# A change to a kernel

A Trainium2 kernel in Tile for eight cores. Each change is traced through the code before it is run; then its result is given, and at the end why.

## The inputs

From the reference program:

~~~python
D_MODEL = 2048
BATCH = 1
SEQ = 512
DEPTH = 1
GRID_W = 64
MIX_WIDTH = D_MODEL
CONV_WIDTH = MIX_WIDTH // 2
NA_HEADS = 16
NA_HEAD_DIM = (MIX_WIDTH - CONV_WIDTH) // NA_HEADS
NA_WIDTH = NA_HEADS * NA_HEAD_DIM
CONV_KERNEL = 31
WIN_ROWS_MAX = 8
WIN_COLS = 16
D_FF = 4 * D_MODEL
IN_COLS = 2 * CONV_WIDTH + 3 * NA_WIDTH
RMS_EPS = 1e-6
LN_EPS = 1e-5
NEG_INF = -1e30
kernel_name = "hybrid_conv_natten_encoder"
_drawn_inputs = setup_float32
def setup_float32(seed: int = 0) -> dict:
    key = jax.random.key(0)
    ks = jax.random.split(key, 16)
    f32 = jnp.float32
    x = jax.random.normal(ks[0], (BATCH, SEQ, D_MODEL), f32)
    w_in = jax.random.normal(ks[1], (DEPTH, D_MODEL, IN_COLS), f32) * D_MODEL ** -0.5
    w_dw = jax.random.normal(ks[2], (DEPTH, CONV_KERNEL, CONV_WIDTH), f32) * CONV_KERNEL ** -0.5
    b_dw = jax.random.normal(ks[3], (DEPTH, CONV_WIDTH), f32) * 0.01
    conv_ln_g = 1.0 + 0.05 * jax.random.normal(ks[4], (DEPTH, CONV_WIDTH), f32)
    conv_ln_b = 0.01 * jax.random.normal(ks[5], (DEPTH, CONV_WIDTH), f32)
    rpb = 0.02 * jax.random.normal(ks[6], (DEPTH, NA_HEADS, 2 * WIN_ROWS_MAX - 1, 2 * WIN_COLS - 1), f32)
    w_out = jax.random.normal(ks[7], (DEPTH, MIX_WIDTH, D_MODEL), f32) * MIX_WIDTH ** -0.5
    w_up = jax.random.normal(ks[8], (DEPTH, D_MODEL, D_FF), f32) * D_MODEL ** -0.5
    w_down = jax.random.normal(ks[9], (DEPTH, D_FF, D_MODEL), f32) * D_FF ** -0.5
    pre_mix_g = 1.0 + 0.05 * jax.random.normal(ks[10], (DEPTH, D_MODEL), f32)
    post_mix_g = 1.0 + 0.05 * jax.random.normal(ks[11], (DEPTH, D_MODEL), f32)
    pre_mlp_g = 1.0 + 0.05 * jax.random.normal(ks[12], (DEPTH, D_MODEL), f32)
    post_mlp_g = 1.0 + 0.05 * jax.random.normal(ks[13], (DEPTH, D_MODEL), f32)
    return {"x": x, "w_in": w_in, "w_dw": w_dw, "b_dw": b_dw, "conv_ln_g": conv_ln_g,
            "conv_ln_b": conv_ln_b, "rpb": rpb, "w_out": w_out, "w_up": w_up, "w_down": w_down,
            "pre_mix_g": pre_mix_g, "post_mix_g": post_mix_g, "pre_mlp_g": pre_mlp_g,
            "post_mlp_g": post_mlp_g}
def setup_float32(seed=0):
    import zlib
    import numpy as np
    out = dict(_drawn_inputs(seed))
    spreads = {}
    factors = {'b_dw': 4.321, 'conv_ln_b': 7.182, 'rpb': 8.0}
    for name, (base, spread) in spreads.items():
        noise = np.random.default_rng([zlib.crc32(name.encode()), seed]).standard_normal(out[name].shape)
        drawn = base * np.exp(spread * noise) if base else spread * noise
        out[name] = __import__('jax').numpy.asarray(drawn.astype(out[name].dtype))
    for name, factor in factors.items():
        out[name] = (out[name] * factor).astype(out[name].dtype)
    return out
def setup_inputs():
    return {k: jnp.asarray(v).astype(jnp.bfloat16) for k, v in setup_float32(0).items()}
~~~

## The kernel

This version passes the check below.

~~~python
from contextlib import ExitStack
from concourse import mybir
import concourse.bass as bass
from concourse.masks import make_identity
AX = ("core_a", "core_b", "hbm")
BF = mybir.dt.bfloat16
F32 = mybir.dt.float32
ALU = mybir.AluOpType
ACTF = mybir.ActivationFunctionType
AXX = mybir.AxisListType.X
GROUPS = [list(range(8))]
NEG = -1.0e30
def input_shard_spec():
    return {
        "x": (None, AX, None),
        "w_out": (None, None, AX),
        "post_mix_g": (None, AX),
        "pre_mlp_g": (None, AX),
        "w_up": (None, None, AX),
        "w_down": (None, AX, None),
        "w_dw": (None, None, AX),
        "b_dw": (None, AX),
        "rpb": (None, AX, None, None),
    }
def kernel(tc, ins, outs):
    nc = tc.nc
    ins = {k: v[:] for k, v in ins.items()}
    out = outs[0]
    x, w_in, w_out = ins["x"][0], ins["w_in"][0], ins["w_out"][0]
    w_up, w_down = ins["w_up"][0], ins["w_down"][0]
    SYNC = mybir.DependencyInfo(mybir.DependencyClass.Sync, mybir.DependencyReason.DATA)
    ET = mybir.EngineType
    with (
        tc.tile_pool(name="sb", bufs=1) as sb,
        tc.tile_pool(name="wk", bufs=2) as wk,
        tc.tile_pool(name="ps", bufs=1, space=bass.MemoryType.PSUM) as ps,
        tc.tile_pool(name="dr", bufs=1, space=bass.MemoryType.DRAM) as dr,
        ExitStack() as stack,
    ):
        stack.enter_context(tc.manual_schedule(engines={ET.PE, ET.DVE, ET.Activation, ET.Pool, ET.SP}))
        hist = []
        def after(inst, *deps):
            for d in deps:
                tc.add_manual_dep(inst.ins, d.ins.name, SYNC, reason="order")
            return inst
        def load(dst, src, depth=5, dep=None):
            d = nc.sync.dma_start(dst, src)
            if len(hist) >= depth:
                after(d, hist[-depth])
            if dep is not None:
                after(d, dep)
            hist.append(d)
            return d
        def bank(i, shape, dt, name):
            return ps.tile(shape, dt, tag=f"b{i}", name=name)
        def bc(ap, shape, axis):
            return ap.unsqueeze(axis).broadcast_to(shape)
        def opened(stream, outs_, n):
            return tc.collective(replica_groups=GROUPS, shared_outs=outs_, sems=n, stream=stream)
        def send(cc, i, dst, src, **kw):
            inc = cc.remote_dma_broadcast_einops(dst, src, remote_sem=cc.sems[i], **kw)
            cc.wait_inc(cc.sems[i], inc, acquire=[dst])
        def gather(dst, src, stream, repeat="R p f -> S p R f", **kw):
            with tc.collective(replica_groups=GROUPS, shared_outs=[dst], sems=1, stream=stream) as cc:
                inc = cc.remote_dma_broadcast_einops(dst, src, remote_sem=cc.sems[0], **(({"repeat": repeat} if repeat else {}) | kw))
                cc.wait_inc(cc.sems[0], inc, acquire=[dst])
        xo = sb.tile([64, 2048], BF, name="xo", tag="xo")
        nc.sync.dma_start(xo[:, 0:1024], x[:, 0:1024])
        pva = sb.tile([16, 128], BF, name="pva")
        nc.scalar.dma_start(pva[:], ins["pre_mix_g"].rearrange("o (k p) -> (o k) p", p=128))
        nc.scalar.dma_start(xo[:, 1024:2048], x[:, 1024:2048])
        wo = sb.tile([128, 16, 256], BF, name="wo", tag="w0")
        wo_v = w_out.rearrange("(k p) c -> p k c", p=128)
        nc.gpsimd.dma_start(wo[:, 4:8, :], wo_v[:, 4:8, :])
        pid = nc.sync.partition_id()
        win = sb.tile([128, 16, 5, 128], BF, name="win", tag="B")
        win_v = w_in.rearrange("(k p) (s c) -> p k s c", p=128, s=5)
        def load_win(k0, k1, s, **kw):
            return load(win[:, k0:k1, s, :], win_v[:, k0:k1, s, bass.ds(pid * 128, 128)], **kw)
        load_win(0, 4, 1)
        load_win(0, 4, 0)
        wl1 = load_win(4, 8, 1)
        pv = sb.tile([52, 128], BF, name="pv")
        nc.sync.dma_start(pv[16:18, :], ins["pre_mlp_g"].rearrange("o (k p) -> (o k) p", p=128))
        nc.sync.dma_start(pv[18:20, :], ins["post_mix_g"].rearrange("o (k p) -> (o k) p", p=128))
        zpad = sb.tile([1, 32], BF, name="zpad")
        nc.vector.memset(zpad[:], 0.0)
        junk = sb.tile([128, 512], BF, name="junk", tag="junk")
        nc.vector.memset(junk[:], 0.0)
        ident = sb.tile([128, 128], BF, name="ident")
        make_identity(nc, ident[:])
        nc.gpsimd.dma_start(pv[20:51, :], ins["w_dw"][0])
        nc.gpsimd.dma_start(pv[51:52, :], ins["b_dw"])
        nc.gpsimd.dma_start(pv[0:8, :], ins["conv_ln_g"].rearrange("o (k p) -> (o k) p", p=128))
        nc.gpsimd.dma_start(pv[8:16, :], ins["conv_ln_b"].rearrange("o (k p) -> (o k) p", p=128))
        rpbd = dr.tile([960], BF, name="rpbd")
        nc.scalar.dma_start(rpbd[0:8].unsqueeze(0), zpad[:, 0:8])
        nc.scalar.dma_start(rpbd[938:960].unsqueeze(0), zpad[:, 8:30])
        nc.scalar.dma_start(rpbd[8:938], ins["rpb"].flatten())
        ones_f = sb.tile([128, 128], F32, name="ones_f")
        nc.vector.memset(ones_f[:], 1.0)
        ones_b = sb.tile([8, 128], BF, name="ones_b")
        nc.vector.memset(ones_b[:], 1.0)
        eps6 = sb.tile([128, 1], F32, name="eps6")
        nc.vector.memset(eps6[:], 1e-6)
        onesm = sb.tile([128, 128], BF, name="onesm")
        nc.vector.memset(onesm[:], 1.0 / 1024)
        onesd = sb.tile([128, 1], BF, name="onesd")
        nc.vector.memset(onesd[:], 1.0 / 2048)
        nc.scalar.preload_act_table_set("natural_log_exp_and_others")
        warm = bank(6, [128, 512], F32, "warm")
        def warmup(n):
            for _ in range(n):
                nc.tensor.matmul(warm[:], junk[:, 0:128], junk[:], start=True, stop=True)
        warmup(5)
        gpp = bank(2, [128, 16], BF, "gpp")
        nc.tensor.transpose(gpp[:], pva[:], ident[0:16, 0:16])
        g_pre = sb.tile([128, 16], F32, name="g_pre")
        nc.vector.tensor_copy(g_pre[:], gpp[:])
        xop = [bank(b, [128, 4, 64], BF, f"xop{p}") for p, b in enumerate((5, 0, 1, 7))]
        xgo = sb.tile([128, 16, 64], BF, name="xgo")
        xg = [sb.tile([128, 8, 4, 64], BF, name=f"xg{p}", tag=f"C{p}") for p in range(4)]
        rb = sb.tile([128, 512], F32, name="rb", tag="rb")
        rrow = sb.tile([8, 64], F32, name="rrow")
        xcol = sb.tile([128, 8, 128], BF, name="xcol")
        U = sb.tile([128, 2, 8, 64], BF, name="U")
        rcg = [sb.tile([128, 8, 4, 64], BF, name=f"rcg{i}", tag=f"P{i}") for i in range(2)]
        yag = [sb.tile([128, 8, 256], BF, name=f"yag{i}", tag=f"P{2 + i}") for i in range(2)]
        mall = [sb.tile([8, 256], BF, name=f"mall{i}") for i in range(2)]
        hr = [[sb.tile([128, 8, 256], BF, name=f"hr{i}{m}", tag=f"E{2 * i + m}") for m in range(2)] for i in range(2)]
        x1 = sb.tile([128, 8, 128], BF, name="x1")
        yblk = ExitStack()
        ycc = yblk.enter_context(opened("y", [t_[:] for t_ in xg] + [rrow[:], xcol[:], U[:, 0, :, :]]
                                        + [t_[:] for t_ in rcg + yag + mall + hr[0] + hr[1]] + [x1[:]], 18))
        xcc = ycc
        def send_x(p, *deps):
            sl = slice(4 * p, 4 * p + 4)
            ev = nc.vector.tensor_tensor(out=xgo[:, sl, :], in0=xop[p][:],
                                         in1=bc(g_pre[:, sl], [128, 4, 64], 2), op=ALU.mult)
            after(ev, *deps)
            send(xcc, 13 + p, xg[p][:].rearrange("p r k n -> p r (k n)"), xgo[:, sl, :].rearrange("p k n -> p (k n)"),
                 repeat="R p f -> S p R f")
            return ev
        for p in range(4):
            for m in range(4 * p, 4 * p + 4):
                nc.tensor.transpose(xop[p][:, m % 4, :], xo[:, 128 * m : 128 * m + 128], ident[0:64, 0:64])
            if p < 2:
                sx = send_x(p)
            if p == 0:
                wl2 = load_win(4, 8, 0, dep=sx)
        warmup(6)
        ss = sb.tile([64, 4], F32, name="ss")
        sqj = sb.tile([64, 1024], BF, name="sqj", tag="bm0")
        nc.scalar.activation(sqj[:], xo[:, 0:1024], ACTF.Square, accum_out=ss[:, 0:1])
        nc.scalar.activation(sqj[:], xo[:, 1024:2048], ACTF.Square, accum_out=ss[:, 1:2])
        nc.vector.tensor_tensor(out=ss[:, 2:3], in0=ss[:, 0:1], in1=ss[:, 1:2], op=ALU.add)
        rdg = sb.tile([64, 64], F32, name="rdg")
        nc.vector.tensor_scalar(out=rdg[:], in0=ident[0:64, 0:64], scalar1=ss[:, 2:3], scalar2=None, op0=ALU.mult)
        xT = sb.tile([128, 16, 64], BF, name="xT")
        for p in range(4):
            nc.scalar.copy(xT[:, 4 * p : 4 * p + 4, :], xop[p][:])
        Lr = sb.tile([128, 2, 257], BF, name="Lr")
        base = rpbd[:]
        flip = sb.tile([128, 128], BF, name="flip")
        nc.gpsimd.memset(flip[:], 0.0)
        nc.gpsimd.affine_select(out=flip[:], in_=flip[:], compare_op=ALU.not_equal, fill=1.0,
                                base=-127, pattern=[[1, 128]], channel_multiplier=1)
        msk = sb.tile([128, 3, 32], F32, name="msk")
        nc.gpsimd.memset(msk[:], 0.0)
        def keep(ap, n, step, base_, mult):
            nc.gpsimd.affine_select(out=ap, in_=ap, compare_op=ALU.is_ge, fill=NEG, base=base_,
                                    pattern=[[step, n]], channel_multiplier=mult)
        keep(msk[:, 0, :], 32, 8, 71, -1)
        keep(msk[:, 0, 16:32], 16, -8, 8 * (7 - 16), 1)
        keep(msk[:, 1, :], 32, 8, 7, -1)
        keep(msk[:, 1, :], 32, -8, 8 * 15, 1)
        keep(msk[:, 2, 0:16], 16, 8, 8 * (-16) + 71, -1)
        keep(msk[:, 2, 16:32], 16, -8, 8 * 7, 1)
        for h in range(2):
            nc.gpsimd.dma_start(
                Lr[:, h, :],
                bass.AP(base.tensor, base.offset + h * 465, [[1, 16], [31, 8], [1, 257]]),
            )
        pvp = bank(2, [128, 52], BF, "pvp")
        nc.tensor.transpose(pvp[:], pv[:], ident[0:52, 0:52])
        pvt = sb.tile([128, 52], F32, name="pvt")
        nc.vector.tensor_copy(pvt[:], pvp[:])
        g_mlp, g_post, wdw_t, bdw_t = pvt[:, 16:18], pvt[:, 18:20], pvt[:, 20:51], pvt[:, 51:52]
        wdh = sb.tile([128, 31], F32, name="wdh")
        nc.vector.tensor_scalar(out=wdh[:], in0=wdw_t, scalar1=0.5, scalar2=None, op0=ALU.mult)
        i32 = sb.tile([128, 32], BF, name="i32")
        nc.vector.tensor_copy(i32[:], ident[:, 0:32])
        for b in range(1, 4):
            nc.vector.tensor_tensor(out=i32[:], in0=i32[:], in1=ident[:, 32 * b : 32 * b + 32], op=ALU.add)
        dg = sb.tile([128, 31, 32], BF, name="dg")
        up = sb.tile([128, 544], BF, name="up")
        nc.gpsimd.memset(up[:], 0.0)
        nc.gpsimd.tensor_tensor(
            out=dg[:], in0=i32[:].unsqueeze(1).broadcast_to([128, 31, 32]),
            in1=wdh[:].unsqueeze(2).broadcast_to([128, 31, 32]), op=ALU.mult)
        rbo = sb.tile([1, 64], F32, name="rbo")
        acc = {s: bank(b, [128, 512], F32, f"acc{s}") for s, b in ((1, 2), (0, 3))}
        def proj(s, ks):
            for k in ks:
                nc.tensor.matmul(acc[s][:].rearrange("p (r n) -> p r n", r=8), win[:, k, s, :],
                                 xg[k // 4][:, :, k % 4, :], start=k == 0, stop=k == 15)
        proj(1, range(0, 4))
        rbp = bank(6, [1, 64], F32, "rbp")
        nc.tensor.matmul(rbp[:], ones_f[0:64, 0:1], rdg[:], start=True, stop=True)
        proj(0, range(0, 4))
        sx = send_x(2, wl1)
        for s in (1, 0):
            load_win(8, 12, s, dep=sx)
        nc.vector.tensor_copy(rbo[:], rbp[:])
        send(xcc, 17, rrow[:], rbo[:], repeat="R p f -> S (R p) f")
        sx = send_x(3, wl2)
        for s in (1, 0):
            load_win(12, 16, s, dep=sx)
        for s in (2, 3, 4):
            for q in range(4):
                load_win(4 * q, 4 * q + 4, s)
        proj(1, range(4, 8))
        proj(0, range(4, 8))
        send(ycc, 0, xcol[:], xT[:].rearrange("p (s m) n -> p s (m n)", m=2), rearrange="R P S F -> S P R F")
        r8 = sb.tile([8, 64], F32, name="r8")
        nc.scalar.activation(r8[:], rrow[:], ACTF.Ln, scale=1.0 / 2048, bias=eps6[0:8, :])
        nc.scalar.activation(r8[:], r8[:], ACTF.Exp, scale=-0.5)
        nc.scalar.preload_act_table_set("exp_and_others")
        r8h = sb.tile([8, 2, 64], BF, name="r8h")
        nc.vector.tensor_copy(r8h[:, 0, :], r8[:])
        nc.vector.tensor_tensor(out=r8h[:, 1, :], in0=r8[:], in1=r8h[:, 0, :], op=ALU.subtract)
        rd8 = sb.tile([8, 2, 8, 64], BF, name="rd8", tag="gsc")
        for z in range(2):
            nc.vector.tensor_tensor(out=rd8[:, z], in0=bc(r8h[:, z, :], [8, 8, 64], 1), in1=bc(ident[0:8, 0:8], [8, 8, 64], 2),
                                    op=ALU.mult)
        proj(1, range(8, 12))
        proj(0, range(8, 12))
        rbP = bank(6, [128, 512], F32, "rbP")
        for z in range(2):
            nc.tensor.matmul(rbP[:], ones_b[:], rd8[:, z].rearrange("p r n -> p (r n)"), start=z == 0, stop=z == 1)
        nc.scalar.copy(rb[:], rbP[:])
        Lps = bank(1, [128, 2, 249], F32, "Lps")
        nc.tensor.matmul(Lps[:], flip[:], Lr[:, :, 0:249], start=True, stop=True)
        Lf = sb.tile([128, 2, 264], F32, name="Lf", tag="Lf")
        nc.gpsimd.memset(Lf[:], 0.0)
        nc.vector.tensor_copy(Lf[:, :, 0:249], Lps[:])
        bm = [sb.tile([128, 3, 256], F32, name=f"bm{h}", tag=f"bm{h}") for h in range(2)]
        for h in range(2):
            for kind, shift in ((0, 8), (1, 0), (2, -8)):
                lo = max(0, -shift)
                hi = min(32, 32 - shift)
                dst = bm[h][:, kind, :].rearrange("p (c r) -> p c r", r=8)
                lf = Lf[:, h, 0:248].rearrange("p (r c) -> p c r", c=31)
                n_main = min(hi, 31 - shift)
                nc.gpsimd.tensor_tensor(
                    out=dst[:, lo:n_main, :],
                    in0=lf[:, lo + shift : n_main + shift, :],
                    in1=msk[:, kind, lo:n_main].unsqueeze(2).broadcast_to([128, n_main - lo, 8]),
                    op=ALU.add,
                )
                if n_main < hi:
                    lf1 = Lf[:, h, 1:249].rearrange("p (r c) -> p c r", c=31)
                    nc.gpsimd.tensor_tensor(
                        out=dst[:, n_main:hi, :],
                        in0=lf1[:, n_main + shift - 1 : hi + shift - 1, :],
                        in1=msk[:, kind, n_main:hi].unsqueeze(2).broadcast_to([128, hi - n_main, 8]),
                        op=ALU.add,
                    )
                if lo > 0:
                    nc.gpsimd.memset(dst[:, 0:lo, :], NEG)
                if hi < 32:
                    nc.gpsimd.memset(dst[:, hi:32, :], NEG)
        lnh = sb.tile([128, 16], F32, name="lnh")
        nc.gpsimd.tensor_scalar(out=lnh[:], in0=pvt[:, 0:16], scalar1=0.5, scalar2=None, op0=ALU.mult)
        xg2 = sb.tile([128, 2, 8, 64], BF, name="xg2")
        xcv = xcol[:].rearrange("p r (m n) -> p m r n", m=2)
        for m in range(2):
            nc.gpsimd.tensor_scalar(out=xg2[:, m], in0=xcv[:, m], scalar1=g_mlp[:, m : m + 1], scalar2=None, op0=ALU.mult)
        g12 = sb.tile([128, 2], F32, name="g12")
        nc.gpsimd.tensor_tensor(out=g12[:], in0=g_mlp, in1=g_post, op=ALU.mult)
        i16 = sb.tile([128, 16], BF, name="i16")
        nc.gpsimd.tensor_copy(i16[:], ident[:, 0:16])
        for b in range(1, 8):
            nc.gpsimd.tensor_tensor(out=i16[:], in0=i16[:], in1=ident[:, 16 * b : 16 * b + 16], op=ALU.add)
        proj(1, range(12, 16))
        proj(0, range(12, 16))
        gsc = sb.tile([128, 512], F32, name="gsc", tag="gsc")
        nc.vector.tensor_tensor(out=gsc[:], in0=acc[1][:], in1=rb[:], op=ALU.mult)
        th = sb.tile([128, 512], F32, name="th", tag="th")
        nc.scalar.activation(th[:], gsc[:], ACTF.Tanh, scale=0.5)
        nc.scalar.preload_act_table_set("natural_log_exp_and_others")
        thr = sb.tile([128, 512], F32, name="thr", tag="asc")
        nc.vector.scalar_tensor_tensor(out=thr[:], in0=th[:], scalar=1.0, in1=rb[:], op0=ALU.add, op1=ALU.mult)
        nc.vector.tensor_tensor(out=up[:, 15:527], in0=acc[0][:], in1=thr[:], op=ALU.mult)
        acc[2] = bank(4, [128, 512], F32, "acc2")
        proj(2, range(0, 10))
        cb = [bank(b, [128, 512], F32, f"cb{i}") for i, b in enumerate((0, 1, 7, 3))]
        csl = [wk.tile([128, 512], BF, name="cs", bufs=4) for _ in range(4)]
        for s in range(8):
            for c in range(4):
                j = 4 * s + c
                if j >= 31:
                    continue
                for i in range(4):
                    nc.tensor.matmul(cb[i][32 * c : 32 * c + 32, :], dg[32 * i : 32 * i + 32, j, :],
                                     up[32 * i : 32 * i + 32, j : j + 512], start=s == 0, stop=(j + 4 >= 31),
                                     tile_position=(32 * i, 32 * c))
        for i in (0, 2):
            nc.scalar.copy(csl[i + 1][:], cb[i + 1][:])
            nc.vector.tensor_copy(csl[i][:], cb[i][:])
        proj(2, range(10, 14))
        cv = [bank(b, [128, 256], F32, f"cv{b}") for b in (2, 6)]
        yc = sb.tile([128, 8, 64], BF, name="yc")
        for i in (1, 0, 3, 2):
            for z in range(2):
                nc.tensor.matmul(cv[z][32 * i : 32 * i + 32, :], i32[:], csl[i][:, 256 * z : 256 * z + 256],
                                 start=True, stop=True)
        nc.vector.tensor_scalar(out=yc[:, 0:4, :].rearrange("p s n -> p (s n)"), in0=cv[0][:], scalar1=bdw_t, scalar2=None,
                                op0=ALU.add)
        nc.scalar.activation(yc[:, 4:8, :].rearrange("p s n -> p (s n)"), cv[1][:], ACTF.Identity, bias=bdw_t)
        send(ycc, 1, U[:, 0, :, :], yc[:], rearrange="R P S F -> S P R F")
        proj(2, range(14, 16))
        qkv = {}
        def evac(s):
            qkv[s] = sb.tile([128, 512], BF, name=f"qkv{s}")
            cr = lambda a: a.rearrange("p (r c) -> p r c", r=8)
            nc.vector.tensor_tensor(out=qkv[s][:].rearrange("p (c r) -> p r c", r=8), in0=cr(acc[s][:]), in1=cr(rb[:]),
                                    op=ALU.mult)
        evac(2)
        acc[3] = bank(5, [128, 512], F32, "acc3")
        u = U[:, 0, :, :]
        nc.scalar.activation(U[:, 1, 0:4, :], u[:, 0:4, :], ACTF.Square)
        nc.vector.tensor_tensor(out=U[:, 1, 4:8, :], in0=u[:, 4:8, :], in1=u[:, 4:8, :], op=ALU.mult)
        proj(3, range(0, 8))
        st = bank(0, [128, 2, 64], F32, "st")
        for R in range(8):
            nc.tensor.matmul(st[:], onesm[:], U[:, :, R, :], start=R == 0, stop=R == 7)
        proj(3, range(8, 16))
        m2s = sb.tile([128, 64], F32, name="m2s")
        nc.scalar.activation(m2s[:], st[:, 0, :], ACTF.Square)
        var = sb.tile([128, 64], F32, name="var")
        nc.vector.tensor_tensor(out=var[:], in0=st[:, 1, :], in1=m2s[:], op=ALU.subtract)
        nc.vector.tensor_scalar(out=var[:], in0=var[:], scalar1=0.0, scalar2=1e-5, op0=ALU.max, op1=ALU.add)
        rstd = sb.tile([128, 64], F32, name="rstd")
        nc.scalar.activation(rstd[:], var[:], ACTF.Ln)
        nc.scalar.activation(rstd[:], rstd[:], ACTF.Exp, scale=-0.5)
        nc.scalar.preload_act_table_set("exp_and_others")
        n1 = sb.tile([128, 8, 64], F32, name="n1", tag="gsc")
        hh = sb.tile([128, 8, 64], F32, name="hh", tag="th")
        tt = sb.tile([128, 8, 64], F32, name="tt", tag="asc")
        rc = sb.tile([128, 8, 64], BF, name="rc")
        quarters = (slice(4, 6), slice(6, 8), slice(0, 2), slice(2, 4))
        fl = lambda a: a.rearrange("p a b -> p (a b)")
        def ln_n(q):
            nc.vector.tensor_tensor(out=n1[:, q, :], in0=u[:, q, :], in1=bc(st[:, 0, :], [128, 4, 64], 1), op=ALU.subtract)
            nc.vector.tensor_tensor(out=n1[:, q, :], in0=n1[:, q, :], in1=bc(lnh[:, q], [128, 4, 64], 2), op=ALU.mult)
        def ln_h(q):
            nc.vector.tensor_tensor(out=hh[:, q, :], in0=n1[:, q, :], in1=bc(rstd[:], [128, 2, 64], 1), op=ALU.mult)
            nc.vector.tensor_tensor(out=hh[:, q, :], in0=hh[:, q, :],
                                    in1=bc(lnh[:, 8 + q.start : 8 + q.stop], [128, 2, 64], 2), op=ALU.add)
            nc.scalar.activation(tt[:, q, :], hh[:, q, :], ACTF.Tanh)
        def ln_out(q):
            nc.vector.scalar_tensor_tensor(out=fl(rc[:, q, :]), in0=fl(tt[:, q, :]), scalar=1.0, in1=fl(hh[:, q, :]),
                                           op0=ALU.add, op1=ALU.mult)
        def send_rc(i):
            send(ycc, 2 + i, rcg[i][:].rearrange("p r k n -> p r (k n)"), rc[:, 4 * i : 4 * i + 4, :].rearrange("p k n -> p (k n)"),
                 repeat="R p f -> S p R f")
        ln_n(slice(4, 8))
        ln_n(slice(0, 4))
        ln_h(quarters[0])
        ln_h(quarters[1])
        ln_out(quarters[0])
        ln_out(quarters[1])
        send_rc(1)
        evac(3)
        ln_h(quarters[2])
        ln_h(quarters[3])
        ln_out(quarters[2])
        ln_out(quarters[3])
        send_rc(0)
        nc.scalar.preload_act_table_set("natural_log_exp_and_others")
        for k in (0, 8, 12):
            load(wo[:, k : k + 4, :], wo_v[:, k : k + 4, :])
        wu = sb.tile([128, 16, 1024], BF, name="wu")
        wu_v = w_up.rearrange("(k p) c -> p k c", p=128)
        u_order = [2 * R + m for m in range(2) for R in range(8)]
        for k in u_order:
            load(wu[:, k, :], wu_v[:, k, :], depth=2)
        qT, kT = qkv[2], qkv[3]
        acc[4] = bank(6, [128, 512], F32, "acc4")
        wins = (0, 64, 192, 256)
        kinds = (0, 1, 1, 2)
        vblk = ((0, 1), (4, 5), (5, 6), (2, 3))
        yatt = [sb.tile([128, 8, 32], BF, name=f"yatt{j}") for j in range(2)]
        sc_banks = ((1, 7), (3, 2))
        pT_banks = (0, 5, 0, 5)
        o_banks = (1, 3)
        pn = {}
        spsd = {}
        sxd = {}
        def scores(jp, h):
            sps = bank(sc_banks[jp][h], [128, 2, 256], F32, "sps")
            for jj in range(2):
                j = 2 * jp + jj
                nc.tensor.matmul(sps[:, jj, :], qT[64 * h : 64 * h + 64, 128 * j : 128 * j + 128],
                                 kT[64 * h : 64 * h + 64, wins[j] : wins[j] + 256], start=True, stop=True)
            spsd[jp, h] = sps
        def soft_a(jp, h):
            sps = spsd[jp, h]
            S = wk.tile([128, 2, 256], F32, name="S")
            nmx = wk.tile([128, 2], F32, name="nmx", bufs=4)
            sm = wk.tile([128, 2], F32, name="sm", bufs=4)
            pe = wk.tile([128, 2, 256], BF, name="pe")
            for jj in range(2):
                nc.vector.scalar_tensor_tensor(out=S[:, jj, :], in0=sps[:, jj, :], scalar=0.125,
                                               in1=bm[h][:, kinds[2 * jp + jj], :], op0=ALU.mult, op1=ALU.add)
            nc.vector.tensor_reduce(out=nmx[:], in_=S[:], axis=AXX, op=ALU.max, negate=True)
            for jj in range(2):
                nc.scalar.activation(pe[:, jj, :], S[:, jj, :], ACTF.Exp, bias=nmx[:, jj : jj + 1],
                                     accum_out=sm[:, jj : jj + 1])
            sxd[jp, h] = (pe, sm)
        def soft_b(jp, h):
            pe, sm = sxd[jp, h]
            rs = wk.tile([128, 2], F32, name="rs", bufs=4)
            pnt = wk.tile([128, 2, 256], BF, name="pnt", bufs=4)
            nc.vector.reciprocal(rs[:], sm[:])
            for jj in range(2):
                nc.vector.tensor_scalar(out=pnt[:, jj, :], in0=pe[:, jj, :], scalar1=rs[:, jj : jj + 1],
                                        scalar2=None, op0=ALU.mult)
            pn[jp, h] = pnt
        opsd = {}
        def pv_tile(j):
            jp, jj = j // 2, j % 2
            if jj == 0:
                opsd[jp] = bank(o_banks[jp], [128, 2, 128], F32, "ops")
            ptp = bank(pT_banks[j], [128, 2, 2, 128], BF, "ptp")
            for h in range(2):
                for kb in range(2):
                    nc.tensor.transpose(ptp[:, h, kb, :], pn[jp, h][:, jj, 128 * kb : 128 * kb + 128], ident[:])
            pT = wk.tile([128, 2, 2, 128], BF, name="pT")
            nc.scalar.copy(pT[:], ptp[:])
            return pT
        def pv_mm(j, pT):
            jp, jj = j // 2, j % 2
            ops = opsd[jp]
            for kb in range(2):
                for h in range(2):
                    nc.tensor.matmul(ops[64 * h : 64 * h + 64, jj, :],
                                     vn[:, vblk[j][kb], 64 * h : 64 * h + 64], pT[:, h, kb, :],
                                     start=kb == 0, stop=kb == 1)
        def pv_out(jp):
            nc.vector.tensor_copy(yatt[jp][:].rearrange("p r c -> p c r"),
                                  opsd[jp][:].rearrange("p j (c r) -> p (j c) r", r=8))
            send(ycc, 4 + jp, yag[jp][:], yatt[jp][:].rearrange("p r c -> p (r c)"), repeat="R p f -> S p R f")
        mixP = [bank(b, [128, 2, 256], F32, f"mixP{i}") for i, b in ()]
        k_order = list(range(4, 8)) + list(range(0, 4)) + list(range(8, 16))
        def mixmm(jp, ks):
            for k in ks:
                rhs = yag[jp][:, k - 8, :] if k >= 8 else rcg[k // 4][:, :, k % 4, 32 * jp : 32 * jp + 32]
                for m in range(2):
                    o = mixP[jp][:, m, :]
                    if k < 8:
                        o = o.rearrange("p (r c) -> p r c", r=8)
                    nc.tensor.matmul(o, wo[:, k, 128 * m : 128 * m + 128], rhs, start=(k == k_order[0] and m == 0),
                                     stop=k == k_order[-1], skip_group_check=True)
        scores(0, 0)
        scores(0, 1)
        proj(4, range(0, 4))
        scores(1, 0)
        scores(1, 1)
        proj(4, range(4, 16))
        soft_a(0, 0)
        soft_a(0, 1)
        soft_b(0, 0)
        soft_a(1, 0)
        soft_b(0, 1)
        evac(4)
        vT = qkv[4]
        p0 = pv_tile(0)
        p1 = pv_tile(1)
        vps = bank(4, [128, 7, 128], BF, "vps")
        for i, st_ in enumerate((0, 128, 256, 384, 64, 192, 320)):
            nc.tensor.transpose(vps[:, i, :], vT[:, st_ : st_ + 128], ident[:])
        vn = sb.tile([128, 7, 128], BF, name="vn")
        nc.scalar.copy(vn[:], vps[:])
        mixP.append(bank(6, [128, 2, 256], F32, "mixP0"))
        mixmm(0, k_order[0:8])
        soft_a(1, 1)
        pv_mm(0, p0)
        pv_mm(1, p1)
        pv_out(0)
        soft_b(1, 0)
        soft_b(1, 1)
        p2_ = pv_tile(2)
        p3_ = pv_tile(3)
        mixP.append(bank(4, [128, 2, 256], F32, "mixP1"))
        mixmm(1, k_order[0:4])
        pv_mm(2, p2_)
        pv_mm(3, p3_)
        pv_out(1)
        mixmm(1, k_order[4:8])
        gpm = sb.tile([128, 256], BF, name="gpm")
        gsrc = ins["post_mlp_g"]
        mG, mg1, r1b = {}, {}, {}
        sqd, msd, r1d = {}, {}, {}
        def norm_a(jp):
            sqm = sb.tile([128, 2, 256], BF, name=f"sqm{jp}", tag=f"bm{jp}")
            nc.scalar.activation(sqm[:], mixP[jp][:], ACTF.Square)
            msr = bank(2, [1, 256], F32, "msr")
            for m in range(2):
                nc.tensor.matmul(msr[:], onesd[:], sqm[:, m, :], start=m == 0, stop=m == 1)
            mrow = sb.tile([1, 256], BF, name=f"mrow{jp}")
            nc.vector.tensor_copy(mrow[:], msr[:])
            send(ycc, 6 + jp, mall[jp][:], mrow[:], repeat="R p f -> S (R p) f")
        def norm_g(jp):
            mG[jp] = sb.tile([128, 2, 256], F32, name=f"mG{jp}", tag=("gsc", "asc")[jp])
            nc.vector.tensor_tensor(out=mG[jp][:], in0=mixP[jp][:], in1=bc(g12[:], [128, 2, 256], 2), op=ALU.mult)
            mg1[jp] = sb.tile([128, 2, 256], F32, name=f"mg1{jp}", tag=("th", "Lf")[jp])
            for m in range(2):
                nc.scalar.activation(mg1[jp][:, m, :], mixP[jp][:, m, :], ACTF.Identity, scale=g_post[:, m : m + 1])
        def norm_r(jp):
            r1p = bank(7, [128, 256], F32, "r1p")
            nc.tensor.matmul(r1p[:], ones_b[:], mall[jp][:], start=True, stop=True)
            r1b[jp] = sb.tile([128, 256], F32, name=f"r1b{jp}")
            nc.scalar.activation(r1b[jp][:], r1p[:], ACTF.Ln, bias=eps6[:])
            nc.scalar.activation(r1b[jp][:], r1b[jp][:], ACTF.Exp, scale=-0.5)
        rc_ = lambda a: a.rearrange("p (r c) -> p r c", r=8)
        hdep = []
        def norm_h(jp):
            hT = sb.tile([128, 2, 256], BF, name=f"hT{jp}")
            for m in range(2):
                nc.vector.tensor_tensor(out=mG[jp][:, m, :], in0=mG[jp][:, m, :], in1=r1b[jp][:], op=ALU.mult)
                hp = nc.vector.tensor_tensor(out=rc_(hT[:, m, :]), in0=rc_(mG[jp][:, m, :]),
                                             in1=xg2[:, m, :, 32 * jp : 32 * jp + 32], op=ALU.add)
                send(ycc, 8 + 2 * jp + m, hr[jp][m][:], hT[:, m, :], repeat="R p f -> S p R f")
            hdep.append(hp)
        x1c = sb.tile([128, 8, 128], BF, name="x1c", tag="rb")
        x1cv = x1c[:].rearrange("p r (m n) -> p m r n", m=2)
        def norm_x(jp):
            nc.vector.tensor_tensor(out=mg1[jp][:], in0=mg1[jp][:], in1=bc(r1b[jp][:], [128, 2, 256], 1), op=ALU.mult)
            for m in range(2):
                nc.vector.tensor_tensor(out=x1cv[:, m, :, 32 * jp : 32 * jp + 32], in0=rc_(mg1[jp][:, m, :]),
                                        in1=xcv[:, m, :, 32 * jp : 32 * jp + 32], op=ALU.add)
        mixmm(0, k_order[8:16])
        norm_a(0)
        norm_g(0)
        mixmm(1, k_order[8:16])
        norm_r(0)
        norm_h(0)
        norm_a(1)
        norm_g(1)
        warm2 = bank(0, [128, 512], F32, "warm2")
        for _ in range(6):
            nc.tensor.matmul(warm2[:], junk[:, 0:128], junk[:], start=True, stop=True)
        ft = sb.tile([128, 8, 4, 8, 16], BF, name="ft")
        f = [ft[:, c] for c in range(8)]
        x1n = sb.tile([128, 8, 128], BF, name="x1n", tag="xo")
        x1d = dr.tile([64, 2048], BF, name="x1d")
        xn = sb.tile([128, 4, 256], BF, name="xn")
        def up_mm(jp, ub, ks):
            for k in ks:
                for c in range(8):
                    nc.tensor.matmul(ub[c // 2][:, c % 2, :], wu[:, k, 128 * c : 128 * c + 128], hr[jp][k % 2][:, k // 2, :],
                                     start=(k == u_order[0] and c % 2 == 0), stop=k == u_order[-1], skip_group_check=True)
        def up_out(jp, ub):
            for c2 in range(4):
                rl = wk.tile([128, 2, 256], BF, name="rl")
                nc.scalar.activation(rl[:], ub[c2][:], ACTF.Relu)
                for z in range(2):
                    rz = rl[:, z, :].rearrange("p (o t i) -> p o t i", o=8, t=2)
                    nc.vector.tensor_tensor(out=f[2 * c2 + z][:, 2 * jp : 2 * jp + 2].rearrange("p t o i -> p o t i"),
                                            in0=rz, in1=rz, op=ALU.mult)
        ub0 = [bank(b, [128, 2, 256], F32, f"ub{b}") for b in (1, 3, 5, 0)]
        up_mm(0, ub0, u_order[0:2])
        norm_r(1)
        norm_h(1)
        norm_x(0)
        norm_x(1)
        send(ycc, 12, x1[:], x1c[:], rearrange="R P S F -> S P R F")
        yblk.close()
        wdB = sb.tile([128, 4, 2048], BF, name="wdB", tag="B")
        wdt = [wdB[:, 0:2], wdB[:, 2:4]]
        wd_v = w_down.rearrange("(k p) c -> p k c", p=128)
        wd2 = [sb.tile([128, 2, 2048], BF, name=f"wd{i}", tag=f"w{i}") for i in range(2)]
        wdt += [w[:] for w in wd2]
        for k in range(8):
            load(wdt[k // 2][:, k % 2, :], wd_v[:, k, :], dep=hdep[1] if k == 0 else None)
        nc.gpsimd.dma_start(gpm[:], bass.AP(gsrc.tensor, gsrc.offset, [[256, 8], [0, 16], [1, 256]]))
        blkf = sb.tile([128, 128], F32, name="blkf")
        nc.gpsimd.tensor_scalar(out=blkf[:].rearrange("p (a b) -> p a b", a=8),
                                in0=bc(i16[:], [128, 8, 16], 1),
                                scalar1=1.0 / 2048, scalar2=None, op0=ALU.mult)
        up_mm(0, ub0, u_order[2:16])
        up_out(0, ub0)
        ub1 = [bank(b, [128, 2, 256], F32, f"ub{b}") for b in (2, 4, 6, 7)]
        up_mm(1, ub1, u_order[0:6])
        xnp = bank(5, [128, 8, 128], BF, "xnp")
        for R in range(8):
            nc.tensor.transpose(xnp[:, R, :], x1[:, R, :], ident[:])
        nc.vector.tensor_copy(x1n[:], xnp[:])
        for m in range(2):
            nc.sync.dma_start(x1d[:].rearrange("n (R m f) -> m n R f", R=8, m=2)[m], x1n[64 * m : 64 * m + 64])
        for j in range(8):
            nc.sync.dma_start(xn[16 * j : 16 * j + 16, :, :],
                              x1d[:].rearrange("(t i) (j f) -> j i t f", t=4, j=8)[j])
        up_mm(1, ub1, u_order[6:16])
        up_out(1, ub1)
        s2 = sb.tile([128, 4], F32, name="s2")
        sqj2 = sb.tile([128, 256], BF, name="sqj2")
        for t in range(4):
            nc.scalar.activation(sqj2[:], xn[:, t, :], ACTF.Square, accum_out=s2[:, t : t + 1])
        e4 = sb.tile([128, 4], F32, name="e4")
        def second_norm():
            p2 = bank(0, [128, 4], F32, "p2")
            nc.tensor.matmul(p2[:], blkf[:], s2[:], start=True, stop=True)
            m2 = sb.tile([128, 4], F32, name="m2")
            nc.vector.tensor_scalar(out=m2[:], in0=p2[:], scalar1=1e-6, scalar2=None, op0=ALU.add)
            nc.vector.scalar_tensor_tensor(out=e4[:], in0=m2[:], scalar=1e-6, in1=m2[:], op0=ALU.mult, op1=ALU.mult)
        sel = sb.tile([128, 2, 32], BF, name="sel")
        nc.gpsimd.memset(sel[:], 0.0)
        for h in range(2):
            nc.gpsimd.tensor_copy(sel[:, h, 16 * h : 16 * h + 16], i16[:])
        part = [sb.tile([128, 2048], BF, name=f"part{i}", tag=f"P{i}") for i in range(4)]
        ev = [sb.tile([128, 2048], BF, name=f"ev{i}", tag=f"E{i}") for i in range(4)]
        rv = [sb.tile([128, 2048], BF, name=f"rv{t}", tag=f"C{t}") for t in range(4)]
        out_v = out[0].rearrange("(o t i) d -> t o i d", o=8, t=4)
        dblk = ExitStack()
        dcc = dblk.enter_context(opened("d", [a[:] for a in rv] + [a[:] for a in ev], 14))
        nsem = 0
        def dsend(dst, src, **kw):
            nonlocal nsem
            send(dcc, nsem, dst, src, **kw)
            nsem += 1
        def push(t, c0, c1):
            dsend(rv[t][:, c0:c1], part[t][:, c0:c1], rearrange="R (S i) f -> S (R i) f", sizes={"S": 8, "i": 16})
        redd, fsd = {}, {}
        def tail_sum(t):
            red = bank(7, [128, 256], F32, "red")
            redd[t] = red
            for h in range(2):
                for g in range(4):
                    c0 = 256 * (2 * g + h)
                    nc.tensor.matmul(red[32 * g : 32 * g + 32, :], sel[:, h, :], rv[t][:, c0 : c0 + 256],
                                     start=h == 0, stop=h == 1, tile_position=(0, 32 * g))
            fs = wk.tile([128, 4], F32, name="fs")
            sqf = wk.tile([128, 256], BF, name="sqf")
            y0 = wk.tile([128, 256], F32, name="y0", bufs=1)
            nc.scalar.activation(sqf[:], red[:], ACTF.Square, accum_out=fs[:, 0:1])
            nc.vector.tensor_tensor(out=y0[:], in0=red[:], in1=gpm[:], op=ALU.mult)
            fsd[t] = (fs, y0)
        def tail_norm(t):
            fs, y0 = fsd[t]
            fp = bank(0, [128, 1], F32, "fp")
            nc.tensor.matmul(fp[:], blkf[:], fs[:, 0:1], start=True, stop=True)
            nc.scalar.activation(fs[:, 1:2], fp[:], ACTF.Ln, bias=e4[:, t : t + 1])
            nc.scalar.activation(fs[:, 2:3], fs[:, 1:2], ACTF.Exp, scale=-0.5)
            fin = wk.tile([128, 256], BF, name="fin")
            nc.vector.scalar_tensor_tensor(out=fin[:], in0=y0[:], scalar=fs[:, 2:3], in1=xn[:, t, :],
                                           op0=ALU.mult, op1=ALU.add)
            nh = 1 if t < 3 else 2
            w = 2048 // nh
            for h in range(nh):
                dsend(ev[t][:, w * h : w * h + w], fin[128 // nh * h : 128 // nh * (h + 1), :],
                      repeat="R (j i) f -> S (R i) (j f)", sizes={"j": 8 // nh, "i": 16})
        def write(t, dep=None):
            nh = 1 if t < 3 else 2
            w = 2048 // nh
            for h in range(nh):
                d = nc.sync.dma_start(out_v[t][:, :, w * h : w * h + w], ev[t][:, w * h : w * h + w])
                if dep is not None:
                    after(d, dep)
        banks = [1, 3, 5, 6, 2, 4]
        nb = 0
        def next_bank(n):
            nonlocal nb
            nb += 1
            return bank(banks[(nb - 1) % 6], [128, n], F32, "db")
        def mm(t, db, c0, c1, ks):
            for k in ks:
                nc.tensor.matmul(db[:], f[k][:, t, :, :].rearrange("p o i -> p (o i)"),
                                 wdt[k // 2][:, k % 2, c0:c1], start=k == 0, stop=k == 7)
        for t in range(4):
            for n in range(4):
                c0 = 512 * n
                if t == 3 and n == 3:
                    da, dc = next_bank(256), next_bank(256)
                    mm(t, da, c0, c0 + 256, range(8))
                    mm(t, dc, c0 + 256, c0 + 512, range(8))
                    nc.vector.tensor_copy(part[t][:, c0 : c0 + 256], da[:])
                    lc = nc.scalar.copy(part[t][:, c0 + 256 : c0 + 512], dc[:])
                else:
                    db = next_bank(512)
                    mm(t, db, c0, c0 + 512, range(4))
                    if n == 2 and t > 0:
                        tail_norm(t - 1)
                    mm(t, db, c0, c0 + 512, range(4, 8))
                    nc.vector.tensor_copy(part[t][:, c0 : c0 + 256], db[:, 0:256])
                    lc = nc.scalar.copy(part[t][:, c0 + 256 : c0 + 512], db[:, 256:512])
                    if n == 1 and t > 0:
                        tail_sum(t - 1)
                if n == 1:
                    push(t, 0, 1024)
                elif t == 3 and n >= 2:
                    push(t, c0, c0 + 512)
                elif n == 3:
                    push(t, 1024, 2048)
                if n == 3 and t > 0:
                    write(t - 1, lc)
                if n == 2 and t == 0:
                    second_norm()
        tail_sum(3)
        tail_norm(3)
        dblk.close()
        write(3)
~~~

## The check

Each version is built for the chip and then run in the instruction-level simulator with its race detector on. The run must end, and the outputs must be finite and agree with the reference within bounds. A version can fail by a data race, a semaphore race, a deadlock, NaN or inf, wrong values, a read of memory that it has not written, or a refusal by the build. The simulator fills memory that was never written with NaN and refuses most reads of bytes that still belong to an earlier tile. Tile gives a tile its slot at its first write; tiles of one tag take their slots in the order in which the code first writes them, while other ready work may be reordered; a deadlock over slots is found when the kernel is built.

## Change 1, to the kernel above

~~~diff
--- before.py
+++ after.py
@@ -321,11 +321,12 @@
         send(ycc, 1, U[:, 0, :, :], yc[:], rearrange="R P S F -> S P R F")
         proj(2, range(14, 16))
         qkv = {}
-        def evac(s):
-            qkv[s] = sb.tile([128, 512], BF, name=f"qkv{s}")
-            cr = lambda a: a.rearrange("p (r c) -> p r c", r=8)
-            nc.vector.tensor_tensor(out=qkv[s][:].rearrange("p (c r) -> p r c", r=8), in0=cr(acc[s][:]), in1=cr(rb[:]),
-                                    op=ALU.mult)
+        def evac(s, c0=0, c1=64):
+            if c0 == 0:
+                qkv[s] = sb.tile([128, 512], BF, name=f"qkv{s}")
+            cr = lambda a: a.rearrange("p (r c) -> p r c", r=8)[:, :, c0:c1]
+            nc.vector.tensor_tensor(out=qkv[s][:].rearrange("p (c r) -> p r c", r=8)[:, :, c0:c1], in0=cr(acc[s][:]),
+                                    in1=cr(rb[:]), op=ALU.mult)
         evac(2)
         acc[3] = bank(5, [128, 512], F32, "acc3")
         u = U[:, 0, :, :]
@@ -355,32 +356,32 @@
             nc.vector.tensor_tensor(out=n1[:, q, :], in0=u[:, q, :], in1=bc(st[:, 0, :], [128, 4, 64], 1), op=ALU.subtract)
             nc.vector.tensor_tensor(out=n1[:, q, :], in0=n1[:, q, :], in1=bc(lnh[:, q], [128, 4, 64], 2), op=ALU.mult)
         def ln_h(q):
-            nc.vector.tensor_tensor(out=hh[:, q, :], in0=n1[:, q, :], in1=bc(rstd[:], [128, 2, 64], 1), op=ALU.mult)
-            nc.vector.tensor_tensor(out=hh[:, q, :], in0=hh[:, q, :],
+            nc.gpsimd.tensor_tensor(out=hh[:, q, :], in0=n1[:, q, :], in1=bc(rstd[:], [128, 2, 64], 1), op=ALU.mult)
+            nc.gpsimd.tensor_tensor(out=hh[:, q, :], in0=hh[:, q, :],
                                     in1=bc(lnh[:, 8 + q.start : 8 + q.stop], [128, 2, 64], 2), op=ALU.add)
             nc.scalar.activation(tt[:, q, :], hh[:, q, :], ACTF.Tanh)
         def ln_out(q):
-            nc.vector.scalar_tensor_tensor(out=fl(rc[:, q, :]), in0=fl(tt[:, q, :]), scalar=1.0, in1=fl(hh[:, q, :]),
+            nc.gpsimd.scalar_tensor_tensor(out=fl(rc[:, q, :]), in0=fl(tt[:, q, :]), scalar=1.0, in1=fl(hh[:, q, :]),
                                            op0=ALU.add, op1=ALU.mult)
         def send_rc(i):
             send(ycc, 2 + i, rcg[i][:].rearrange("p r k n -> p r (k n)"), rc[:, 4 * i : 4 * i + 4, :].rearrange("p k n -> p (k n)"),
                  repeat="R p f -> S p R f")
         ln_n(slice(4, 8))
         ln_n(slice(0, 4))
-        ln_h(quarters[0])
-        ln_h(quarters[1])
-        ln_out(quarters[0])
-        ln_out(quarters[1])
+        for i in (0, 1):
+            ln_h(quarters[i])
+        for i in (0, 1):
+            ln_out(quarters[i])
         send_rc(1)
+        for i in (2, 3):
+            ln_h(quarters[i])
+        for i in (2, 3):
+            ln_out(quarters[i])
+        send_rc(0)
         evac(3)
-        ln_h(quarters[2])
-        ln_h(quarters[3])
-        ln_out(quarters[2])
-        ln_out(quarters[3])
-        send_rc(0)
         nc.scalar.preload_act_table_set("natural_log_exp_and_others")
         for k in (0, 8, 12):
-            load(wo[:, k : k + 4, :], wo_v[:, k : k + 4, :])
+            load(wo[:, k : k + 4, :], wo_v[:, k : k + 4, :], depth=2)
         wu = sb.tile([128, 16, 1024], BF, name="wu")
         wu_v = w_up.rearrange("(k p) c -> p k c", p=128)
         u_order = [2 * R + m for m in range(2) for R in range(8)]
@@ -390,7 +391,7 @@
         acc[4] = bank(6, [128, 512], F32, "acc4")
         wins = (0, 64, 192, 256)
         kinds = (0, 1, 1, 2)
-        vblk = ((0, 1), (4, 5), (5, 6), (2, 3))
+        vblk = ((0, 1), (2, 3), (3, 4), (5, 6))
         yatt = [sb.tile([128, 8, 32], BF, name=f"yatt{j}") for j in range(2)]
         sc_banks = ((1, 7), (3, 2))
         pT_banks = (0, 5, 0, 5)
@@ -463,34 +464,41 @@
                         o = o.rearrange("p (r c) -> p r c", r=8)
                     nc.tensor.matmul(o, wo[:, k, 128 * m : 128 * m + 128], rhs, start=(k == k_order[0] and m == 0),
                                      stop=k == k_order[-1], skip_group_check=True)
+        proj(4, range(0, 4))
         scores(0, 0)
         scores(0, 1)
-        proj(4, range(0, 4))
+        proj(4, range(4, 8))
         scores(1, 0)
         scores(1, 1)
-        proj(4, range(4, 16))
+        proj(4, range(8, 16))
         soft_a(0, 0)
         soft_a(0, 1)
         soft_b(0, 0)
+        soft_b(0, 1)
         soft_a(1, 0)
-        soft_b(0, 1)
-        evac(4)
-        vT = qkv[4]
         p0 = pv_tile(0)
         p1 = pv_tile(1)
-        vps = bank(4, [128, 7, 128], BF, "vps")
-        for i, st_ in enumerate((0, 128, 256, 384, 64, 192, 320)):
-            nc.tensor.transpose(vps[:, i, :], vT[:, st_ : st_ + 128], ident[:])
+        evac(4, 0, 40)
+        evac(4, 40, 64)
+        vT = qkv[4]
         vn = sb.tile([128, 7, 128], BF, name="vn")
-        nc.scalar.copy(vn[:], vps[:])
+        vpsA = bank(4, [128, 4, 128], BF, "vpsA")
+        vpsB = bank(7, [128, 3, 128], BF, "vpsB")
+        for i, st_ in enumerate((0, 128, 64, 192)):
+            nc.tensor.transpose(vpsA[:, i, :], vT[:, st_ : st_ + 128], ident[:])
+        nc.scalar.copy(vn[:, 0:4, :], vpsA[:])
+        for i, st_ in enumerate((320, 256, 384)):
+            nc.tensor.transpose(vpsB[:, i, :], vT[:, st_ : st_ + 128], ident[:])
         mixP.append(bank(6, [128, 2, 256], F32, "mixP0"))
-        mixmm(0, k_order[0:8])
-        soft_a(1, 1)
+        mixmm(0, k_order[0:2])
         pv_mm(0, p0)
         pv_mm(1, p1)
         pv_out(0)
+        nc.vector.tensor_copy(vn[:, 4:7, :], vpsB[:])
+        soft_a(1, 1)
         soft_b(1, 0)
         soft_b(1, 1)
+        mixmm(0, k_order[2:8])
         p2_ = pv_tile(2)
         p3_ = pv_tile(3)
         mixP.append(bank(4, [128, 2, 256], F32, "mixP1"))
@@ -513,7 +521,7 @@
             nc.vector.tensor_copy(mrow[:], msr[:])
             send(ycc, 6 + jp, mall[jp][:], mrow[:], repeat="R p f -> S (R p) f")
         def norm_g(jp):
-            mG[jp] = sb.tile([128, 2, 256], F32, name=f"mG{jp}", tag=("gsc", "asc")[jp])
+            mG[jp] = sb.tile([128, 2, 256], BF, name=f"mG{jp}", tag=("gsc", "asc")[jp])
             nc.vector.tensor_tensor(out=mG[jp][:], in0=mixP[jp][:], in1=bc(g12[:], [128, 2, 256], 2), op=ALU.mult)
             mg1[jp] = sb.tile([128, 2, 256], F32, name=f"mg1{jp}", tag=("th", "Lf")[jp])
             for m in range(2):
@@ -529,8 +537,8 @@
         def norm_h(jp):
             hT = sb.tile([128, 2, 256], BF, name=f"hT{jp}")
             for m in range(2):
-                nc.vector.tensor_tensor(out=mG[jp][:, m, :], in0=mG[jp][:, m, :], in1=r1b[jp][:], op=ALU.mult)
-                hp = nc.vector.tensor_tensor(out=rc_(hT[:, m, :]), in0=rc_(mG[jp][:, m, :]),
+                nc.vector.tensor_tensor(out=hT[:, m, :], in0=mG[jp][:, m, :], in1=r1b[jp][:], op=ALU.mult)
+                hp = nc.vector.tensor_tensor(out=rc_(hT[:, m, :]), in0=rc_(hT[:, m, :]),
                                              in1=xg2[:, m, :, 32 * jp : 32 * jp + 32], op=ALU.add)
                 send(ycc, 8 + 2 * jp + m, hr[jp][m][:], hT[:, m, :], repeat="R p f -> S p R f")
             hdep.append(hp)
@@ -544,8 +552,9 @@
         mixmm(0, k_order[8:16])
         norm_a(0)
         norm_g(0)
-        mixmm(1, k_order[8:16])
+        mixmm(1, k_order[8:12])
         norm_r(0)
+        mixmm(1, k_order[12:16])
         norm_h(0)
         norm_a(1)
         norm_g(1)
~~~

### Trace

1. The diff, in order.
 - `evac` gains a column range; the `qkv[s]` tile is created only when `c0 == 0`.
 - `ln_h` and `ln_out` move from DVE to Pool (`n1`, `hh`, `tt`, `rc`); both halves of `rc` now come before `evac(3)`.
 - The three `wo` loads use `depth=2`.
 - `vblk` becomes ((0,1),(2,3),(3,4),(5,6)).
 - `proj(4)` (bank 6) is interleaved with `scores` (banks 1, 7, 3, 2).
 - `soft_b(0, 1)` precedes `soft_a(1, 0)`; V is evacuated in two parts; `vps` splits into `vpsA` (bank 4) and `vpsB` (bank 7).
 - `mixmm(0)` splits 2 + 6 around `pv_mm`; `soft_a(1, 1)` moves after `pv_out(0)`.
 - `mG` becomes bf16 (tags gsc, asc); `norm_h` goes through `hT` in place.
 - `mixmm(1, 8:16)` splits around `norm_r(0)`.

2. `evac`. `evac(2)` and `evac(3)` take the defaults 0 and 64, the full tile. `evac(4, 0, 40)` writes `qkv[4]` viewed "p (c r) -> p r c" over c 0..39, which is flat columns 0..319; `evac(4, 40, 64)` creates nothing, since `c0` is 40, and writes 320..511. The inputs `acc[4]` and `rb` are viewed as "p (r c)" with the same c slice, shape [128, 8, 40] and then [128, 8, 24]. The union is all 512 columns.

3. Does the V block order match the windows? `vpsA` holds starts 0, 128, 64, 192 as blocks 0..3, and `vpsB` holds 320, 256, 384 as 4..6. With `wins = (0, 64, 192, 256)` the needs are j=0: 0,128 → (0,1); j=1: 64,192 → (2,3); j=2: 192,320 → (3,4); j=3: 256,384 → (5,6). The new `vblk` is exactly that. The furthest column `vpsA` reads is 192+127 = 319, inside the first `evac` part.

4. Is `vn` written before each read? `pv_mm(0)` and `pv_mm(1)` read blocks 0..3, written by `nc.scalar.copy(vn[:, 0:4, :], vpsA[:])`, earlier in the code. `pv_mm(2)` and `pv_mm(3)` read 3..6; 4..6 come from `nc.vector.tensor_copy(vn[:, 4:7, :], vpsB[:])`, also traced earlier. The read-after-write waits are generated from these accesses.

5. Pool operands. In `ln_h` the inputs are `n1`, `rstd`, `lnh` and `hh`; in `ln_out`, `tt` and `hh`, output `rc`: all SBUF. `st`, in PSUM, is read only by `ln_n`, which stays on DVE. The Trainium skill states that GpSimd cannot access PSUM, and nothing moved does. `scalar_tensor_tensor` on Pool is a new use: an immediate scalar, two fp32 SBUF tensors and a bf16 output. The Trainium skill does not say that Pool lacks it, which leaves a small build risk.

6. Could the Pool pieces race? For quarter 4:6, Pool writes `hh`, ACT writes `tt`, and Pool reads both into `rc`; the dependencies are tracked per tile. `send_rc(1)` reads `rc[:, 4:8]` while quarters 2 and 3 write 0:4, which is disjoint. Every partition of each Pool instruction is read back in place, with no shift across cores. `gsc`, `th` and `asc` later go to `mG` and `mg1`; their first writes wait for release by the Pool and ACT readers, all earlier in the code.

7. Does moving `evac(3)` stall anything for ever? It needs `acc[3]` and `rb`, and now follows `ln_n` on DVE without waiting for Pool. `scores(0, 0)` waits on it after `proj(4, 0:4)`, which needs bank 6 released by `cv[1]`, read by the `yc` activation long before. There is no cycle.

8. The `wo` loads wait on `hist[-2]`, an earlier DMA on the same SP queue; that only tightens the order.

9. Bank 7. Its tenants in order are `cb[2]`, `sps(0,1)`, `vpsB`, `r1p`, `ub1`. `vpsB` is first written after `soft_a(0, 1)` read `sps`, which DVE does before `evac(4)`. `r1p` waits for the DVE copy of blocks 4..6. Bank 4: `acc[2]`, `vpsA`, `mixP1`; the ACT copy of `vpsA` precedes the first `mixmm(1)`. Sizes are 1024 and 768 bytes, under 2 KiB.

10. A deadlock over the in-order engines? DVE: `soft_a(1, 0)`, two `evac(4)`, the `pv_out(0)` copy, the `vn` copy, `soft_a(1, 1)`. PE: `pv_tile(0)`, `pv_tile(1)`, `vpsA`, `vpsB`, `mixmm(0)` with k=4,5, `pv_mm(0)`, `pv_mm(1)`. `pv_out(0)` needs those `pv_mm`, which need `vn[0:4]` and the p0 and p1 copies on ACT; ACT's earlier work is `soft_a(1, 0)`'s Exp, already fed by DVE. `mixmm` with k=4,5 needs `rcg[1]`, sent before. The chain goes forward only.

11. Rotating slots. `pe` and `S` have two: the third `pe` at `soft_a(1, 0)` takes `pe(0,0)`'s slot after `soft_b(0, 0)`; the fourth takes `pe(0,1)`'s after `soft_b(0, 1)`, now earlier still. `pT` has two: `pv_tile(2)` comes after `pv_mm(0)`. `pnt` has four for four tiles.

12. PSUM accumulation. `mixmm(0)` starts at k=4, m=0, which clears bank 6's bits; m=1 then overwrites. Between its chunks PE writes banks 1, 0 and 5, never 6. `proj(4)` keeps bank 6 alone while `scores` uses 1, 7, 3 and 2. `mixmm(1)`, in bank 4, is interrupted by `r1p` in bank 7. The Trainium skill ties the clearing to the written bank and quadrants, so no sum is lost. `k_order` chunks 0:2, 2:8 and 8:16 cover all sixteen k.

13. `norm_r(0)` inside `mixmm(1)`: PE waits for `mall[0]`, sent in `norm_a(0)` on every core from `mixP[0]` alone, so no core needs another core's second half.

14. `norm_h`. `hT[:, m, :]` gets `mG * r1b`, then an in-place add over the identical [128, 8, 32] pattern; each element is read and written at the same address. `send` follows the add. The bf16 `mG` and product add two roundings of about 2^-9 relative to a value that is stored as bf16 anyway, so the shift should stay small. `mG` shrinks within a slot sized by `gsc` or `asc`.

15. Weighing. No step found a fault that must occur. The riskiest new access is `pv_mm(2)` and `pv_mm(3)` reading `vn` blocks 4..6, closed by the DVE copy from `vpsB` ahead of it. The remaining doubts are the Pool form of `scalar_tensor_tensor` and the bf16 rounding of `mG`. The forecast is that the version should pass.

Verdict before the run: it passes the check (chance of passing: 87 in 100).

### Result

The version was refused by the build.

~~~text
ValueError: I-616: Engine Pool is invalid for TensorScalarPtr instruction. Must be DVE. A scalar_tensor_tensor runs only on the Vector engine (DVE), and the compiler refuses the program. Use nc.vector.scalar_tensor_tensor
~~~

## Trying a fix

Steps 5 and 15 of the trace named this risk, the Pool form of `scalar_tensor_tensor`, and let it pass. The message refuses exactly that: engine Pool for a TensorScalarPtr instruction, which must be DVE. The only such call is in `ln_out`; it goes back to `nc.vector`, while `ln_h` stays on Pool.

~~~diff
--- before.py
+++ after.py
@@ -362,5 +362,5 @@
             nc.scalar.activation(tt[:, q, :], hh[:, q, :], ACTF.Tanh)
         def ln_out(q):
-            nc.gpsimd.scalar_tensor_tensor(out=fl(rc[:, q, :]), in0=fl(tt[:, q, :]), scalar=1.0, in1=fl(hh[:, q, :]),
+            nc.vector.scalar_tensor_tensor(out=fl(rc[:, q, :]), in0=fl(tt[:, q, :]), scalar=1.0, in1=fl(hh[:, q, :]),
                                            op0=ALU.add, op1=ALU.mult)
         def send_rc(i):
~~~

The refused instruction is gone, and the `tensor_tensor` calls left on Pool have forms the kernel already builds. DVE now waits in `ln_out` for Pool and ACT before `evac(3)`; neither needs `evac(3)` for those quarters, so no cycle arises. No tile or bank changes size. What remains is a fault hidden behind the build refusal, such as the bf16 `mG`, the new bank 7 tenant or the reordered slots; the trace found none. Chance of passing: 85 in 100.

The patched version passed the check.

The run confirms that the refusal is cured and that the rest of the change passes the check; no hunk was tested alone, and nothing was run on a chip. The patch gives up the Pool placement of `ln_out`, so DVE meets the Pool and ACT results before it reaches `evac(3)`. `evac(3)` could stand ahead of the `ln_out` calls, or `ln_out` could be split on Pool into a `tensor_scalar` and a `tensor_tensor`.

## Why change 1 failed

The engine decides this case, whatever the shapes, dtypes and memory of the operands: the build accepts a `scalar_tensor_tensor` only on DVE. The rule comes from the build's message. The Trainium skill's bar on GpSimd in PSUM is a separate matter. Before the change `ln_out` was issued on `nc.vector`, as are the calls for `thr` and in `soft_a`, `second_norm` and `tail_norm`.

On a chip. The build refuses this version, so no program exists and nothing reaches a chip.

The trace in hindsight. Step 5 reached the deciding line and called it "a new use", but left only "a small build risk", and step 15 repeated that as a doubt. A missing prohibition was taken as near permission. The printed kernel gave a hint: it uses Pool for `tensor_tensor`, `tensor_scalar`, `tensor_copy`, `memset` and `affine_select`, while every `scalar_tensor_tensor` is on `nc.vector`. That is no proof, but this was the one instruction kind without a precedent on its new engine, and the chance of passing should have been much lower.

Step 5 also says that `st` is read only by `ln_n`, which is false: `m2s` on ScalarE and `var` on DVE read it too. Neither runs on Pool, so its point that Pool does not touch PSUM stands.

Step 9's lists of tenants are incomplete: bank 7 also holds `xop[3]` before and `red` after, and bank 4 is used again by `ub1` and by the `db` tiles. Step 12's "banks 1, 0 and 5" omits banks 3 and 4, which `pv_mm(2)`, `pv_mm(3)` and `mixmm(1)` write between the chunks of `mixmm(0)`; bank 6 is still left alone. In step 8 the wait on `hist[-2]` replaces the one on `hist[-5]`. The wait only paces the loads, and the matmuls that read `wo` wait for its own loads. None of these slips bears on the refusal.

Step 7's remark that `evac(3)` does not wait for Pool no longer holds for the patched version, where `ln_out` precedes it on DVE. Its conclusion does hold: `ln_h` and the Tanh need nothing from `evac(3)`, so there is no cycle. The patched version keeps every other hunk, and together they passed the check.

To carry over. When an instruction is moved to another engine, check that this kind of instruction exists there, apart from whether its operands are reachable: `scalar_tensor_tensor` runs only on the Vector engine, even with all operands in SBUF.
